# A change to a kernel

A Trainium2 kernel in raw Bass. Each change is traced through the code before it is run; then its result is given, and at the end why.

## The inputs

From the reference program:

~~~python
D_MODEL = 1024
BATCH = 1
SEQ = 512
DEPTH = 1
D_MIX = D_MODEL
D_HGRN = D_MIX // 2
HGRN_HEAD_DIM = 128
HGRN_HEADS = D_HGRN // HGRN_HEAD_DIM
HGRN_CHUNK = 64
D_ATTN = D_MIX - D_HGRN
ATTN_HEAD_DIM = 64
ATTN_HEADS = D_ATTN // ATTN_HEAD_DIM
DILATED_PATTERNS = ((128, 1), (512, 4), (2048, 16))
D_IN_PROJ = 4 * D_HGRN + 3 * D_ATTN
N_EXPERTS = 32
TOP_K = 4
D_EXPERT = D_MODEL
SWIGLU_ALPHA = 1.702
SWIGLU_LIMIT = 7.0
MOE_BLOCK = 128
NORM_EPS = 1e-6
kernel_name = 'hymba_hgrn2_dilated_moe_block'
_drawn_inputs = setup_inputs
def setup_inputs(seed: int = 0) -> dict:
    key = jax.random.key(seed)
    ks = jax.random.split(key, 16)
    f32 = jnp.float32
    nrm = lambda k, shape, scale: jax.random.normal(k, shape, f32) * scale
    return {
        'x': jax.random.normal(ks[0], (BATCH, SEQ, D_MODEL), f32),
        'norm1_g': 1.0 + nrm(ks[1], (DEPTH, D_MODEL), 0.02),
        'w_in': nrm(ks[2], (DEPTH, D_MODEL, D_IN_PROJ), D_MODEL ** -0.5),
        'hgrn_lb_logits': nrm(ks[3], (DEPTH + 1, D_HGRN), 0.5),
        'hgrn_norm_g': 1.0 + nrm(ks[4], (DEPTH, D_HGRN), 0.02),
        'attn_norm_g': 1.0 + nrm(ks[5], (DEPTH, D_ATTN), 0.02),
        'w_out': nrm(ks[6], (DEPTH, D_MIX, D_MODEL), D_MIX ** -0.5),
        'norm2_g': 1.0 + nrm(ks[7], (DEPTH, D_MODEL), 0.02),
        'router_w': nrm(ks[8], (DEPTH, D_MODEL, N_EXPERTS), D_MODEL ** -0.5),
        'router_b': nrm(ks[9], (DEPTH, N_EXPERTS), 0.01),
        'w_up': nrm(ks[10], (DEPTH, N_EXPERTS, D_MODEL, 2 * D_EXPERT), D_MODEL ** -0.5),
        'b_up': nrm(ks[11], (DEPTH, N_EXPERTS, 2 * D_EXPERT), 0.01),
        'w_down': nrm(ks[12], (DEPTH, N_EXPERTS, D_EXPERT, D_MODEL), D_EXPERT ** -0.5),
        'b_down': nrm(ks[13], (DEPTH, N_EXPERTS, D_MODEL), 0.01),
        'final_norm_g': 1.0 + nrm(ks[14], (D_MODEL,), 0.02),
    }
def setup_inputs(seed=0):
    import zlib
    import numpy as np
    out = dict(_drawn_inputs(seed))
    spreads = {}
    factors = {'hgrn_norm_g': 3.163, 'b_up': 8.0, 'b_down': 8.0, 'final_norm_g': 2.872}
    for name, (base, spread) in spreads.items():
        noise = np.random.default_rng([zlib.crc32(name.encode()), seed]).standard_normal(out[name].shape)
        drawn = base * np.exp(spread * noise) if base else spread * noise
        out[name] = __import__('jax').numpy.asarray(drawn.astype(out[name].dtype))
    for name, factor in factors.items():
        out[name] = (out[name] * factor).astype(out[name].dtype)
    return out
~~~

## The kernel

This version passes the check below. Parts that the changes do not touch are left out, as marked.

~~~python
import math
from contextlib import ExitStack
import numpy as np
import concourse.bass as bass
from concourse import mybir
F32 = mybir.dt.float32
F32R = mybir.dt.float32r
BF16 = mybir.dt.bfloat16
I32 = mybir.dt.int32
ALU = mybir.AluOpType
ACT = mybir.ActivationFunctionType
AX = mybir.AxisListType
P = 128
SEQ = 512
TT = SEQ // P
D = 1024
DK = D // P
# ... lines 18 to 23 left out
NE = 32
TOPK = 4
# ... lines 26 to 35 left out
UPC = DK
DNC = DK // 2
NC = UPC + DNC
LARGES = (NE - 4) // 2
STEP = P // 4
BIG, LESS = 3, 2
BLK = BIG * STEP
BIAS_ROWS = 3 * NE
QUARTER = D // 4
PEELED = 28
AFTER = PEELED
# ... lines 47 to 52 stand in the diff
    cols = {}
    cols["ident"] = (p == f) * 1.0
    cols["ones"] = np.ones((P, P))
    cols["before"] = (p < f) * 1.0
    cols["iota"] = np.broadcast_to(f, (P, P)) * 1.0
    blocks = []
    for delta in range(TT - 1, -1, -1):
        d = P * delta + p - f
        count = np.zeros((P, P))
        for window, dil in PATTERNS:
            count += (d >= 0) & (d % dil == 0) & (d // dil <= window // dil)
        blocks.append(np.where(count > 0, np.log(np.maximum(count, 1)) * DH ** 0.5, NEG))
    cols["pairs"] = np.concatenate(blocks, 1)
    cols["chunk_causal"] = ((p // CH == f // CH) & (p <= f)) * 1.0
    cols["chunk_go"] = np.broadcast_to((np.arange(SEQ) % CH != 0)[None, :], (P, SEQ)) * 1.0
# ... lines 68 to 79 stand in the diff
        at += a.shape[1]
    return np.concatenate(list(cols.values()), 1).astype(np.float32), where
def hybrid_moe_block(nc, x, norm1_g, w_in, lb_logits, hgrn_g, attn_g, w_out, norm2_g, router_w,
                     router_b, w_up, b_up, w_down, b_down, final_g, consts, out, where):
# ... lines 84 to 87 left out
    acc_dram = nc.dram_tensor("expert_rows", (SEQ + P, D), F32, kind="Internal").ap()
    normed_dram = nc.dram_tensor("normed_rows", (SEQ + P, D), F32, kind="Internal").ap()
    ctx = ExitStack()
    with ctx:
        sems = {}
        def S(name):
            if name not in sems:
                sems[name] = ctx.enter_context(nc.semaphore(name))
            return sems[name]
        top = [16512]
        def at(name, shape, dt=F32):
            size = int(np.prod(shape[1:])) * (2 if dt is BF16 else 4)
# ... lines 100 to 106 stand in the diff
            a, b = where[name]
            return C[:, a:b]
        ident, ones = cst("ident"), cst("ones")
        bias_up = at("bias_up_parts", [BIAS_ROWS, NF], BF16)
        bias_down = at("bias_down_parts", [BIAS_ROWS, D], BF16)
        pos_t = at("pos_t", [P, TT, NE + 2])
        vals_t = at("vals_t", [P, TT, NE + 2, 2])
        row_t = at("row_t", [P, NE + 2], I32)
        row_f = at("row_f", [P, NE + 2])
        row_s = at("row_twice", [P, NE + 2])
        gate_t = at("gate_t", [P, BIG, NE + 2])
        block_off = at("block_off", [P, MAXX])
        small = at("small", [P, 336])
        CNT = at("counts_i", [P, 2 * MAXX + 8], I32)
        rb_rows = at("rb_rows", [P, NE])
        shared = top[0]
        def over(name, shape, offset, dt=F32):
            return nc.alloc_sbuf_tensor_at(name, shape, dt, offset=offset)
        X = at("x_rows", [P, TT, D])
        ht0 = top[0]
        HT = at("h_T", [P, DK, SEQ])
# ... lines 128 to 173 left out
        H2 = over("h2_rows", [P, TT, D], v0 + 16384)
# ... lines 175 to 181 left out
        LG = over("router_work", [P, 8, TT * NE], oa0)
# ... lines 183 to 190 left out
        XQ = over("gathered_quarters", [P, BIG, QUARTER], xg0)
        xq = over("x_slots_turned", [P, BIG, DK, STEP], xg0 + 4096)
        xs = over("x_slots", [P, DK, BLK], xg0 + 4096)
        LN = over("lin", [P, BIG * 256], xg0 + 7168)
        GL = over("glu", [P, BIG, 256], xg0 + 7168)
        SG = over("sig", [P, BIG * 256], xg0 + 10240)
        As = over("a_slots", [P, BIG, 2 * DNC, STEP], xg0 + 13312)
        As_last = over("a_slots_last", [P, LESS, 2 * DNC, STEP], xg0 + 4096)
        SELT_last = over("token_sel_last", [P, SEQ], xg0, F32R)
        YP = over("y_parts", [P, 2, D], oa0, F32R)
        Y = over("y_rows", [P, D], oa0 + 4096)
        top[0] = hg0 + 49152
        sel0 = top[0]
        SEL = at("slot_sel", [P, TT, P])
        SEL1 = at("slot_sel_next", [P, TT, P])
        BSU = at("bias_sel_up", [BIAS_ROWS, STEP], BF16)
        BSD = at("bias_sel_down", [BIAS_ROWS, STEP], BF16)
        ID = at("expert_ids", [P, NE + 2], I32)
        ES = at("bias_row_at", [P, NE + 1])
# ... lines 210 to 216 stand in the diff
        order_work = over("order_work", [P, 8 * NE], oa0 + 4096)
        TW = over("turn_work", [P, TOPK, TT, NE], oa0 + 4096)
# ... lines 219 to 225 stand in the diff
        items = over("item_work", [P, MAXX, NE], sel0)
        itw = over("block_work", [P, 2 * TT, NE], oa0 + 8192)
        XF = over("expert_sums", [P, TT, D], pair_at[OVER_PAIR])
        GF = over("final_g_rows", [P, D], pair_at[OVER_PAIR + 2])
        YF = over("final_out", [P, TT, D], pair_at[OVER_PAIR + 1])
        PS = ctx.enter_context(nc.psum_tensor("psum", [P, 8, 512], F32))
# ... lines 232 to 248 left out
        key_col, rank, is_small, place = (small[0:NE, 112 + n:113 + n] for n in range(4))
# ... lines 250 to 308 left out
        U = PS[:, 0:BIG, :]
        Yp = PS[:, 4:6, :]
        T = PS[:, 6:8, :].rearrange("p b (k m) -> p (b k) m", m=P)
        Tflat = PS[:, 6:8, :].rearrange("p b f -> p (b f)")
# ... lines 313 to 318 stand in the diff
        t_full, t_free = S("t_full"), S("t_free")
        xs_ready = S("xs_ready")
        sel_ready, idxg_ready = S("sel_ready"), S("idxg_ready")
        slot_ready, turns_ready = S("slot_ready"), S("turns_ready")
        gathered, acc_added, idxs_ready, y_ready = S("gathered"), S("acc_added"), S("idxs_ready"), S("y_ready")
# ... lines 324 to 350 left out
            return Chunks(0, 0, UPC + NC * (p - 1))
        def over_chunks(j):
            return FurtherChunks(j, NC, NC * NE)
# ... lines 354 to 364 stand in the diff
        HALVES = BIGS = NE // 2
        MOVED = HALVES - 1
        X0, ROWS, X1 = range(3)
# ... lines 368 to 375 left out
        def rows_before(p):
            return 1 + sum(groups(q) for q in range(2, p + 1))
        def d_of_chunk(row, k):
            return row[:, k:k + (P - 1) * DK + 1:DK]
        def quarter(j):
            return slice(j * STEP, (j + 1) * STEP)
        block = ctx.enter_context(nc.Block())
        @block.sync
        def _(sp):
# ... lines 385 to 387 left out
            sp.dma_start(C[:, 0:2 * P], consts[:, 0:2 * P]).then_inc(S("c_in"), 16)
            sp.dma_start(vec_rows[0:8, :], norm1_g.rearrange("o (k p) -> (o k) p", p=P)).then_inc(S("vec_in"), 16)
            sp.dma_start(vec_rows[8:16, :], lb_logits.rearrange("r (k p) -> (r k) p", p=P)).then_inc(S("vec_in"), 16)
            sp.dma_start(vec_rows[16:20, :], hgrn_g.rearrange("o (k p) -> (o k) p", p=P)).then_inc(S("vec_in"), 16)
            sp.dma_start(vec_rows[20:24, :], attn_g.rearrange("o (k p) -> (o k) p", p=P)).then_inc(S("vec_in"), 16)
# ... lines 393 to 399 stand in the diff
                if 3 <= c < 3 + TT + 1:
                    sp.dma_start(acc_dram[(c - 3) * P:(c - 2) * P, :], ZR[:, :]).then_inc(S("zeros_out"), 16)
# ... lines 402 to 419 left out
            def load_pair(q, n, m, e):
# ... lines 421 to 423 left out
                if kind == "up":
                    src = w_up[bass.ds(e, 1), c * P:(c + 2) * P, :].rearrange("e (p t) n -> p (e t n)", t=2)
                else:
                    src = w_down[bass.ds(e, 1), 2 * c * P:2 * (c + 2) * P, :].rearrange("e (p t) n -> p (e t n)", t=4)
                sp.dma_start(pair_raw[q.slot(m) // 2][:, :], src).then_inc(raw_landed[q.slot(m) // 2], 16)
            def step(q, e_up, e_down):
                for n in range(0, NC, 2):
# ... lines 431 to 436 stand in the diff
            full(sp, "oT", 3)
            sp.dma_start(G2[:, :], norm2_g.to_broadcast([P, D])).then_inc(S("g2_in"), 16)
            load_pair(SECOND, 0, 0, 1)
            norv = normed_dram[0:SEQ, :].rearrange("(t p) d -> p t d", p=P)
            for i in range(TT):
# ... lines 442 to 446 left out
                sp.dma_start(norv[:, i, :], H2[:, i, :]).then_inc(S(f"normed_out{i}"), 16)
# ... lines 448 to 451 left out
            def expert_at(n):
                return sp.value_load(ID[0:1, bass.ds(n, 1)], min_val=0, max_val=NE - 1)
            sp.wait_ge(ids_ready, 1)
            for p in range(2, PEELED):
                step(step_chunks(p), expert_at(p), expert_at(p - 1))
            for p in range(AFTER, NE):
                step(step_chunks(p), expert_at(p), expert_at(p - 1))
# ... lines 459 to 465 stand in the diff
                sp.dma_start(XF[:, i, :], accv[:, i, :]).then_inc(S(f"xf_in{i}"), 16)
            sp.wait_ge(S("blocks_known"), 1)
            nx = sp.value_load(CNT[0:1, 0:1], min_val=0, max_val=len(TURNS))
            sp.wait_ge(S("xf_added"), TT)
            for turn, (first, end) in enumerate(TURNS):
                with sp.If(nx > turn):
                    sp.wait_ge(S("items_ready"), 1)
                    with sp.Fori(first, end) as j:
                        ex = sp.value_load(CNT[0:1, bass.ds(j + MAXX, 1)], min_val=0, max_val=NE - 1)
# ... lines 475 to 484 left out
        def _(pool):
            pool.memset(warm[:, 0:1], 1.0).then_inc(S("warm"), 1)
            pool.memset(ZR[:, :], 0.0).then_inc(S("zero_rows"), 1)
            for m in range(4):
                n, k = m // 2, m % 2 * 2
                pool.wait_ge(S("w_out_high"), m + 1)
                pool.tensor_tensor(WOL[:, 1, n, k:k + 2, :], Wb[:, 1, n, k:k + 2, :], WOH[:, n, k:k + 2, :].bitcast(F32),
                                   ALU.subtract).then_inc(S("w_out_low"), 1)
            def gather(g, col):
                pool.sem_inc(S("rows_wanted"), 1)
                pool.tensor_copy(IDXG[0:BLK, 0:1], row_t[0:BLK, bass.ds(col, 1)]).then_inc(idxg_ready, 1)
                pool.wait_ge(idxg_ready, g + 1)
                pool.sem_inc(S("gathers_begun"), 1)
                pool.indirect_dma_start(XG[:, :], None, normed_dram, bass.IndirectOffsetOnAxis(IDXG[:, 0:1], 0),
                                        bounds_check=None, oob_is_err=False).then_inc(gathered, 16)
            def gather_quarters(p):
                pool.wait_ge(gathered, rows_before(p - 1) * 16)
                if p == 2:
                    pool.wait_ge(t_full, X1 + 1)
# ... lines 504 to 506 left out
                pool.tensor_copy(IDXQ[:, 0:groups(p)], row_q[:, 0:groups(p), bass.ds(expert_at(p), 1)].rearrange("p g o -> p (g o)")
                                 ).then_inc(S("idxq_ready"), 1)
                pool.wait_ge(S("idxq_ready"), p - 1)
                pool.sem_inc(S("gathers_begun"), 1)
                for g in range(groups(p)):
                    pool.indirect_dma_start(XQ[:, g, :], None, normed_dram.rearrange("r (j f) -> (r j) f", j=4),
# ... lines 513 to 525 stand in the diff
            for i in range(TT):
                pool.wait_ge(S(f"normed_out{i}"), 16)
            pool.wait_ge(t_free, ROWS + 1)
            pool.sem_inc(idxg_ready, 2)
            pool.indirect_dma_start(XG[:, :], None, normed_dram, bass.IndirectOffsetOnAxis(IDXG[:, 0:1], 0),
                                    bounds_check=None, oob_is_err=False).then_inc(gathered, 16)
# ... lines 532 to 535 left out
            gather_quarters(3)
            def moe_step(moved, ahead):
                if moved.n == BIG:
# ... lines 539 to 545 stand in the diff
                pool.wait_ge(S(f"xf_in{i}"), 16)
                pool.tensor_tensor(X[:, i, :], X[:, i, :], XF[:, i, :], ALU.add).then_inc(S("xf_added"), 1)
            pool.wait_ge(S("blocks_known"), 1)
# ... lines 549 to 570 left out
        def _(act):
# ... lines 572 to 582 left out
            act.activation(XN[:, 2, :], X[:, 2, :], ACT.Copy, scale=r1[:, 2:3]).then_inc(S("xn_third"), 1)
            def w_high(c):
# ... lines 585 to 591 left out
                act.activation(dst, WPR[:, c % 2, :, :], ACT.Copy).then_inc(S("w_in_high"), 1)
# ... lines 593 to 595 left out
            for k in range(DK):
                full(act, "hT", k)
                act.activation(HX[:, k, :], bank("hT", k), ACT.Copy, scale=g1c[:, k:k + 1]).then_inc(S("h_high"), 1)
# ... lines 599 to 606 left out
            for h in range(HH):
                w_high(8 + h)
                full(act, "q", h)
                act.activation(Q[:, h, :], bank("q", h), ACT.Copy).then_inc(free_sem("q", h), 1)
# ... lines 611 to 618 left out
            for j in range(4):
                full(act, "v", j)
                act.activation(V[:, j, :], bank("v", j), ACT.Copy).then_inc(free_sem("v", j), 1)
            def projected(h, j):
# ... lines 623 to 626 left out
                else:
                    buf = {"aq": AQ, "ak": AK, "av": AV}[g]
                    act.activation(buf[:, j, :], bank(g, j), ACT.Copy).then_inc(free_sem(g, j), 1)
# ... lines 630 to 647 left out
            for h in range(AH):
# ... lines 649 to 662 left out
                if h in W_OUT_AFTER:
# ... lines 664 to 671 left out
                    act.activation(WOH[:, n, k:k + 2, :], Wb[:, 1, n, k:k + 2, :], ACT.Copy).then_inc(S("w_out_high"), 1)
# ... lines 673 to 677 left out
            for j in range(4):
                full(act, "oT", j)
                act.activation(OTH[:, j, :], bank("oT", j), ACT.Copy, scale=agc[:, j:j + 1]).then_inc(S("attn_high"), 1)
            def silu(q, n, up_chunks_end):
# ... lines 682 to 684 left out
                lin, sig = (b[:, 0:n * 256].rearrange("p (m t f) -> p m t f", t=4, f=STEP) for b in (LN, SG))
                act.activation(lin, Uflat[:, 0:2 * n, :, :, 1], ACT.Copy, bias=1.0 / ALPHA, scale=1.0 / ALPHA).then_inc(lin_ready, 1)
                act.activation(sig, Uflat[:, 0:2 * n, :, :, 0], ACT.Silu, scale=ALPHA).then_inc(u_free, 1)
            def expert_at(n):
                return act.value_load(ID[0:1, bass.ds(n, 1)], min_val=0, max_val=NE - 1)
            def y_highs(n, column, banks, part):
                for j in range(4):
                    for g in range(n):
                        ins = act.activation(YP[quarter(g), part, j * 256:(j + 1) * 256], banks[quarter(j), g, :], ACT.Copy,
                                             scale=gate_t[quarter(j), g, bass.ds(column, 1)])
                    ins.then_inc(y_high, 1)
# ... lines 696 to 702 stand in the diff
                        ins = act.activation(Y[quarter(g), j * 256:(j + 1) * 256], Yp2[r, g, :], ACT.Copy,
                                             scale=gate_t[r, g, bass.ds(column, 1)])
                ins.then_inc(y_ready, 1)
            def outputs(q, down_chunks_end):
                if q.n == BIG:
                    y_rows(q.nth, expert_at(q.expert), down_chunks_end)
                else:
                    act.wait_ge(chunk_used, down_chunks_end)
                    if not isinstance(q.nth, int) or q.nth:
                        act.wait_ge(added, q.nth * MOVES)
                    y_highs(LESS, expert_at(q.expert), Yp2, 0)
            def bias_row(buf, row, done):
                act.activation(buf[:, :], ones[0:BIAS_ROWS, 0:STEP], ACT.Copy, scale=row).then_inc(done, 1)
            def of_expert(e):
                return cst("expert_row")[0:BIAS_ROWS, bass.ds(e, 1)]
            def of_place(n):
                return ES[0:BIAS_ROWS, bass.ds(n, 1)]
# ... lines 720 to 725 left out
            def router_half(i, n):
# ... lines 727 to 729 left out
                act.activation(H2T[:, i % 2, 4 * n:4 * n + 4, :], bank("h2T", i, n).rearrange("p (k m) -> p k m", m=P),
                               ACT.Copy).then_inc(free_sem("h2T", i, n), 1)
            full(act, "xa", 2 * TT - 1)
            act.wait_ge(S("c_rest"), 16)
            bias_row(BSU, of_expert(0), bsu_ready)
            for i in range(TT):
                for n in range(2):
                    freed(act, "x2", i, n)
                    c = slice(n * 512, (n + 1) * 512)
                    act.activation(H2[:, i, c], X[:, i, c], ACT.Square, accum_out=ss2[:, i, n:n + 1]).then_inc(S("ss2"), 1)
                    if i and n == 0:
                        router_half(i - 1, 1)
                act.wait_ge(S("mean_eps"), 5 + i)
                root(act, r2[:, i:i + 1], mean2[:, i:i + 1])
            router_half(TT - 1, 1)
# ... lines 745 to 754 stand in the diff
            silu(0, groups(0), FIRST.count(UPC))
            act.wait_ge(ids_ready, 1)
            moe_step(1, SECOND, None, groups(1))
            act.wait_ge(S("turn_gates"), 1)
            for p in range(2, PEELED):
                moe_step(p, step_chunks(p), Place(p - 2), groups(p))
            for p in range(AFTER, NE):
                moe_step(p, step_chunks(p), Place(p - 2), groups(p))
            act.wait_ge(chunk_used, END.count(1 - DNC))
# ... lines 764 to 770 stand in the diff
            nx = act.value_load(CNT[0:1, 0:1], min_val=0, max_val=len(TURNS))
            more = act.value_load(CNT[0:1, 1:2], min_val=0, max_val=MAXX)
            for turn, (first, end) in enumerate(TURNS):
                with act.If(nx > turn):
                    with act.Fori(first, end) as j:
                        act.wait_ge(S("items_ready"), 1)
                        ex = act.value_load(CNT[0:1, bass.ds(j + MAXX, 1)], min_val=0, max_val=NE - 1)
                        bias_row(BSU, of_expert(ex), bsu_ready)
                        bias_row(BSD, of_expert(ex), bsd_ready)
                        silu(j + NE, BIG, over_chunks(j).count(UPC))
                        act.wait_ge(chunk_used, over_chunks(j).count(NC))
                        act.wait_ge(added, (j + MOVED) * MOVES)
                        y_highs(BIG, 0, Yp2, 0)
# ... lines 784 to 791 left out
        def _(dve):
            link_count = [0]
            def link(ins):
                link_count[0] += 1
                ins.then_inc(S("dve_link"), 1)
                dve.wait_ge(S("dve_link"), link_count[0])
# ... lines 798 to 839 left out
            for k in range(DK):
                dve.wait_ge(S("h_high"), k + 1)
                dve.scalar_tensor_tensor(HL[:, k, :], bank("hT", k), g1c[:, k:k + 1], HX[:, k, :].bitcast(F32),
                                         ALU.mult, ALU.subtract).then_inc(free_sem("hT", k), 1)
# ... lines 844 to 847 left out
            dve.tensor_tensor(lbe[:, 4:8], lbc[:, 4:8], lbm, ALU.subtract).then_inc(S("lb_shifted"), 1)
# ... lines 849 to 890 left out
            def decays(h):
# ... lines 892 to 895 left out
                link(dve.tensor_tensor_scan(B[:, :], cst("chunk_go"), F[:, h, :], 0.0, ALU.mult, ALU.add))
# ... lines 897 to 899 left out
                dve.tensor_tensor(chunked(DE[:, :]), end, bc, ALU.subtract).then_inc(S("decays"), 1)
                dve.tensor_tensor(chunked(DD[:, :]), bc, mid, ALU.subtract).then_inc(S("decays"), 1)
# ... lines 902 to 910 left out
            dve.wait_ge(S("c_rest"), 16)
# ... lines 912 to 1024 left out
            for j in range(4):
                dve.wait_ge(S("attn_high"), j + 1)
                dve.scalar_tensor_tensor(OTL[:, j, :], bank("oT", j), agc[:, j:j + 1], OTH[:, j, :].bitcast(F32),
                                         ALU.mult, ALU.subtract).then_inc(free_sem("oT", j), 1)
# ... lines 1029 to 1049 left out
            def choose(t):
# ... lines 1051 to 1062 left out
                dve.scalar_tensor_tensor(LG[:, 2, tile], logit, fourth, LG[:, 4, tile], ALU.is_gt, ALU.add).then_inc(S("selected"), 1)
# ... lines 1064 to 1079 left out
                    normed(i)
            choose(TT - 1)
            normed(TT - 1)
# ... lines 1083 to 1090 stand in the diff
            link(dve.tensor_copy(counts, bank("pos")[:, TT * NE:TT * NE + NE]))
            def slot_values():
                link(dve.tensor_scalar(pos_t[:, :, 0:NE], lgv(5), -1.0, None, ALU.add))
                link(dve.tensor_tensor(vals_t[:, :, 0:NE, 0:1].rearrange("p t e o -> p t (e o)"), spread(cst("tok"), NE), pos_t[:, :, 0:NE], ALU.subtract))
            def gates():
                dve.wait_ge(S("lg_exp"), 1)
                link(dve.tensor_tensor(LG[:, 1, :], LG[:, 1, :], LG[:, 2, :], ALU.mult))
# ... lines 1098 to 1100 left out
            def order_experts():
                link(dve.scalar_tensor_tensor(key_row, counts, float(NE), cst("iota")[:, 0:NE], ALU.mult, ALU.subtract))
                link(dve.tensor_copy(twice[0:NE, :].rearrange("p (a e) -> p a e", a=4), ident[0:NE, 0:NE].unsqueeze(1).broadcast_to([NE, 4, NE])))
                link(dve.tensor_tensor(diag[0:NE, :], key_row[0:NE, :], ident[0:NE, 0:NE], ALU.mult))
                link(dve.tensor_reduce(key_col, diag[0:NE, :], AX.X, ALU.add))
# ... lines 1106 to 1113 stand in the diff
                link(dve.tensor_scalar(perm[0:NE, :], cst("iota")[0:NE, 0:NE + 1], place, None, ALU.is_equal))
                dve.tensor_scalar(diag[0:NE, :], ident[0:NE, 0:NE], is_small, None, ALU.mult).then_inc(order_ready, 1)
            def ordered():
# ... lines 1117 to 1120 left out
                dve.tensor_scalar(ID[:, 0:NE], Yflat[:, 0:NE], float(SEQ), None, ALU.add).then_inc(ids_ready, 1)
            last = small[:, 128:160]
            def further_blocks():
                ext, cnt = small[:, 96:128], small[:, 160:192]
                link(dve.scalar_tensor_tensor(cnt, cut_row[:, :], float(STEP), counts, ALU.mult, ALU.add))
                link(dve.tensor_scalar(ext, cnt, float(BLK), None, ALU.is_gt))
                for k in range(2, FURTHER + 1):
                    link(dve.scalar_tensor_tensor(ext, cnt, float(k * BLK), ext, ALU.is_gt, ALU.add))
                link(dve.tensor_tensor_scan(last, ones[:, 0:NE], ext, 0.0, ALU.mult, ALU.add))
                turns = ext[:, 0:len(TURNS)]
                link(dve.tensor_scalar(turns, cst("turn_from"), last[:, NE - 1:NE], None, ALU.is_lt))
                link(dve.tensor_reduce(cnt[:, 0:1], turns, AX.X, ALU.add))
                link(dve.tensor_tensor(turns, turns, cst("turn_size"), ALU.mult))
# ... lines 1134 to 1152 left out
            def block_values():
# ... lines 1154 to 1160 left out
                link(dve.tensor_tensor(vals_t[:, :, 0:NE, 0:1].rearrange("p t e o -> p t (e o)"), spread(cst("tok"), NE), place_of, ALU.subtract))
                dve.tensor_copy(CNT[:, MAXX:2 * MAXX], itf[:, :]).then_inc(S("items_ready"), 1)
            def make_sel(col, offset=None):
                for i in range(TT):
                    p_col = pos_t[:, i, bass.ds(col, 1)]
                    if offset is None:
                        ins = dve.tensor_scalar(SEL[:, i, :], cst("iota"), p_col, None, ALU.is_equal)
                    else:
                        ins = dve.tensor_scalar(SEL[:, i, :], cst("iota"), p_col, offset, ALU.subtract, ALU.is_equal)
                    ins.then_inc(sel_ready, 1)
            def gate_rows(src, cols):
                for g in range(BIG):
                    for j in range(4):
                        ins = dve.tensor_copy(gate_t[j * STEP:(j + 1) * STEP, g, cols], src[g * STEP:(g + 1) * STEP, :])
                return ins
            def slot_rows(use, col):
                dve.wait_ge(t_full, use + 1)
                dump = cst("dump_row")[:, 0:1]
                dve.tensor_tensor(row_f[:, bass.ds(col, 1)], Tflat[:, 0:1], dump, ALU.add)
                dve.tensor_tensor(row_t[:, bass.ds(col, 1)], Tflat[:, 0:1], dump, ALU.add).then_inc(slot_ready, 1)
# ... lines 1181 to 1187 stand in the diff
                link(dve.tensor_tensor_scan(LG[:, 4, :], cst("tile_go"), sel, 0.0, ALU.mult, ALU.add))
                link(dve.tensor_tensor(LG[:, 4, :], LG[:, 4, :], sel, ALU.mult))
                grid = TW.rearrange("p k t e -> p k (t e)")
                turn = cst("iota")[:, 1:1 + TOPK].unsqueeze(2).broadcast_to([P, TOPK, TT * NE])
                link(dve.tensor_tensor(grid, LG[:, 4, :].unsqueeze(1).broadcast_to([P, TOPK, TT * NE]), turn, ALU.is_equal))
                for n in range(2):
                    for k in range(TOPK):
                        dve.tensor_tensor(TB[:, k, :, :, n:n + 1].rearrange("p t e o -> p t (e o)"), TW[:, k, :, :],
                                          vals_t[:, :, 0:NE, n:n + 1].rearrange("p t e o -> p t (e o)"), ALU.mult)
                dve.tensor_tensor(TP.rearrange("p k t e -> p k (t e)"), grid, pos.unsqueeze(1).broadcast_to([P, TOPK, TT * NE]), ALU.mult
                                  ).then_inc(S("turn_values"), 1)
# ... lines 1199 to 1210 stand in the diff
                for g in range(LESS):
                    for half in range(2):
                        dve.tensor_scalar(row_s[quarter(2 * half + g), 0:NE], rows[quarter(g), 0:NE, 0], dump[quarter(g), :], None, ALU.add)
                for g in range(BIG):
                    for j in range(4):
                        ins = dve.tensor_scalar(row_q[quarter(j), g, :], rows[quarter(g), 0:NE, 0], 4.0,
                                                cst("dump_quarter")[quarter(g), j:j + 1], ALU.mult, ALU.add)
                ins.then_inc(S("quarter_rows"), 1)
                gate_rows(rows[:, 0:NE, 1], slice(0, NE)).then_inc(S("turn_gates"), 1)
                for t in range(TT):
                    ins = dve.tensor_scalar(tokens[:, t * P:(t + 1) * P], cst("iota"), float(t * P), None, ALU.add)
                link(ins)
            def x_rows(use, n):
                dve.wait_ge(t_full, use + 1)
                dve.tensor_copy(xs[:, :, 0:n * STEP], T[:, :, 0:n * STEP]).then_inc(t_free, 1)
            def x_turned(p, up_chunks_end):
                dve.wait_ge(gathered, rows_before(p) * 16)
                dve.wait_ge(chunk_used, up_chunks_end)
                n = groups(p)
# ... lines 1230 to 1244 left out
            def y_lows(q, n, column, banks, part):
                for j in range(4):
                    dve.wait_ge(y_high, q * 4 + (j + 1))
                    c = slice(j * 256, (j + 1) * 256)
                    for g in range(n):
                        low = YP[quarter(g), 1, c] if n == BIG else YP[quarter(LESS + g), part, c]
                        ins = dve.scalar_tensor_tensor(low, banks[quarter(j), g, :], gate_t[quarter(g), g, bass.ds(column, 1)],
                                                       YP[quarter(g), part, c].bitcast(F32), ALU.mult, ALU.subtract)
                    if j % 2:
                        ins.then_inc(y_low, 1)
            def token_sels(n, column, sel):
                rows, row = (slice(0, BLK), row_f) if n == BIG else (slice(0, P), row_s)
                dve.tensor_scalar(sel[rows, :], tokens[rows, :], row[rows, bass.ds(column, 1)], None, ALU.is_equal).then_inc(token_sel, 1)
# ... lines 1258 to 1264 left out
                    add_part(by_tile(m), banks[m % len(banks)]).then_inc(added, 1)
            def expert_at(n):
                return dve.value_load(ID[0:1, bass.ds(n, 1)], min_val=0, max_val=NE - 1)
# ... lines 1268 to 1274 stand in the diff
                        ins = dve.tensor_scalar(Y[quarter(g), j * 256:(j + 1) * 256], Yp2[r, g, :],
                                                gate_t[r, g, bass.ds(column, 1)], None, ALU.mult)
                ins.then_inc(y_ready, 1)
            def outputs(q, down_chunks_end, banks):
                if q.n == BIG:
                    y_rows(q.nth, expert_at(q.expert), down_chunks_end)
                else:
                    y_lows(q.nth, LESS, expert_at(q.expert), Yp2, 0)
                    add_moved(q.nth, banks)
            def moe_step(p, q, moved, before, n, n_next, also=()):
                if moved is not None:
                    outputs(moved, q.count(0), MOVE_BANKS)
                if before.n == LESS:
                    token_sels(LESS, expert_at(before.expert), SELT)
# ... lines 1289 to 1295 left out
                    blocks()
                dve.wait_ge(chunk_used, q.count(NC))
                a_rows(p, n, As)
# ... lines 1299 to 1309 stand in the diff
            turn_values()
            turn_sels()
            dve.wait_ge(chunk_used, FIRST.count(UPC))
            x_rows(X1, groups(1))
            turn_rows()
            swiglu(0, groups(0))
            a_rows(0, groups(0), As)
            moe_step(1, SECOND, None, Place(0), groups(1), groups(2))
            blocks_in = {2: (further_blocks, block_starts), 3: (block_offsets, block_values)}
            for p in range(2, PEELED):
                moe_step(p, step_chunks(p), Place(p - 2), Place(p - 1), groups(p), groups(p + 1), blocks_in.get(p, ()))
            for p in range(AFTER, NE):
                moe_step(p, step_chunks(p), Place(p - 2), Place(p - 1), groups(p), groups(p + 1) if p < NE - 1 else None)
# ... lines 1323 to 1325 left out
            last_column = expert_at(NE - 1)
            y_lows(HALVES - 2, LESS, expert_at(NE - 2), Yp2, 0)
            token_sels(LESS, last_column, SELT_last)
            y_lows(HALVES - 1, LESS, last_column, Yp_last, 1)
# ... lines 1330 to 1364 left out
        def _(pe):
# ... lines 1366 to 1393 left out
            def project(g, j):
                c = 4 * GORDER.index(g) + j
                rows = g in ("v", "av")
                pe.wait_ge(S("w_in_low"), c - j + 4 if rows else c + 1)
# ... lines 1398 to 1445 left out
            def hgrn_outputs(h):
# ... lines 1447 to 1450 left out
                for i in range(TT):
                    pe.matmul(o[:, i, :], A[:, b, i, :], V[:, i, h * P:(h + 1) * P], start=(i == 0), stop=False,
                              skip_group_check=True)
                for c in range(1, NCH):
                    r = slice(c % 4 * CH, (c % 4 + 1) * CH)
                    ins = pe.matmul(o[r, c // 4, :], QB[:, b, c * CH:(c + 1) * CH], ST[:, c, :], start=False, stop=(c == NCH - 1),
                                    skip_group_check=True)
# ... lines 1458 to 1577 left out
            def select(n, use, col):
                pe.wait_ge(sel_ready, n * TT + TT)
                pe.wait_ge(t_free, use)
# ... lines 1581 to 1583 left out
                ins.then_inc(t_full, 1)
            def next_rows():
                pe.wait_ge(sel_ready, 2 * TT)
                pe.wait_ge(t_free, ROWS)
                for i in range(TT):
                    ins = pe.matmul(Tflat[:, 0:2], SEL1[:, i, :], vals_t[:, i, 1:3, 0], start=(i == 0), stop=(i == TT - 1))
                ins.then_inc(t_full, 1)
# ... lines 1591 to 1603 left out
            def x_transposed(g, use, n):
                pe.wait_ge(gathered, g * 16)
                pe.wait_ge(t_free, use)
                pe.sem_inc(S("row_turns"), 1)
                rows = n * STEP
                for k in range(DK):
                    ins = pe.transpose(T[:, k, 0:rows], d_of_chunk(XG[0:rows, :], k), ident[0:rows, 0:rows])
                ins.then_inc(t_full, 1)
# ... lines 1612 to 1622 left out
            def up_chunk(q, c, n, turned=False):
                if c % 2 == 0:
                    pe.wait_ge(raw_landed[q.slot(c) // 2], q.landed(c))
                w = raw[q.slot(c)]
                for g in range(n):
                    slots = xq[:, g, c, :] if turned else xs[:, c, quarter(g)]
                    for j in range(4):
                        ins = pe.matmul(U[quarter(j), g, :], slots, up_columns(w, j), start=False, stop=(c == UPC - 1))
                ins.then_inc(chunk_used, 1)
            def down_bias(p, n, y_free, banks=Yp2):
# ... lines 1633 to 1636 left out
                for g in range(n):
                    for j in range(4):
                        pe.matmul(banks[quarter(j), g, :], BSD[:, :], bias_down[:, j * 256:(j + 1) * 256], start=(g % 2 == 0), stop=False,
                                  skip_group_check=True)
# ... lines 1641 to 1669 left out
            def moe_step(p, q, moved, n_before, n, n_next):
                up_bias(p, n)
                if p == 1:
                    pe.wait_ge(t_free, X1 + 1)
                else:
                    pe.wait_ge(xs_ready, p - 1)
                for c in range(UPC):
                    up_chunk(q, c, n, p > 1)
                    if moved is not None and moved.n == LESS and 3 <= c < 7:
                        move(moved.nth, moved.nth, LESS, 2 * c - 6, MOVE_BANKS)
                        move(moved.nth, moved.nth, LESS, 2 * c - 5, MOVE_BANKS)
# ... lines 1681 to 1684 left out
                elif moved.n == LESS:
                    y_free = added, moved.nth * MOVES + MOVES
                else:
                    y_free = y_ready, moved.nth * 2 + 2
                down_bias(p - 1, n_before, y_free)
                for c in range(DNC):
                    down_chunk(q, UPC + c, c, n_before)
# ... lines 1692 to 1708 stand in the diff
                    x_transposed(1, X1, groups(1))
            turns()
            moe_step(1, SECOND, None, groups(0), groups(1), groups(2))
            for p in range(2, PEELED):
                moe_step(p, step_chunks(p), Place(p - 2), groups(p - 1), groups(p), groups(p + 1))
            for p in range(AFTER, NE):
                moe_step(p, step_chunks(p), Place(p - 2), groups(p - 1), groups(p), groups(p + 1) if p < NE - 1 else None)
            down_bias(NE - 1, LESS, (t_free, OVER), Yp_last)
            for c in range(DNC):
                if c == 2:
                    pe.wait_ge(u_free, NE)
                    pe.wait_ge(token_sel, HALVES - 1)
                    pe.wait_ge(y_low, 2 * HALVES - 2)
# ... lines 1722 to 1724 left out
                down_chunk(END, c, c, LESS, As_last, Yp_last)
            pe.wait_ge(token_sel, HALVES)
            for m in range(MOVES):
                if m % TT == 0:
                    pe.wait_ge(y_low, 2 * HALVES - 1 + m // TT)
# ... lines 1730 to 1734 left out
            for turn, (first, end) in enumerate(TURNS):
                with pe.If(nx > turn):
                    with pe.Fori(first, end) as j:
# ... lines 1738 to 1745 left out
                        pe.wait_ge(t_free, j * 2 + (OVER + 2))
# ... lines 1747 to 1754 left out
def kernel(**inputs):
# ... lines 1756 to 1760 left out
    consts, where = shape_constants()
# ... lines 1762 to 1768 left out
~~~

## The check

Each version is built for the chip and then run in the instruction-level simulator with its race detector on. The run must end, and the outputs must be finite and agree with the reference within bounds. A version can fail by a data race, a semaphore race, a deadlock, NaN or inf, wrong values, a read of memory that it has not written, or a refusal by the build. The simulator fills memory that was never written with NaN and refuses most reads of bytes that still belong to an earlier tile.

## Change 1, to the kernel above

~~~diff
--- before.py
+++ after.py
@@ -47,6 +47,10 @@
 OVER_PAIR = 3
 MOVES = 2 * TT
 FURTHER = -(-(SEQ + STEP) // BLK) - 1
+def rank_of_slot():
+    s = np.arange(STEP)
+    inner = s // 4 + 8 * np.array([0, 2, 1, 3])[s % 4]
+    return np.concatenate([inner + g * STEP for g in range(BIG)] + [np.arange(BLK, P)])
 def shape_constants():
     p = np.arange(P)[:, None]
     f = np.arange(P)[None, :]
@@ -68,12 +72,13 @@
     cols["tile_go"] = np.broadcast_to((np.arange(TT * NE) % NE != 0)[None, :], (P, TT * NE)) * 1.0
     cols["free"] = np.concatenate([p >= 2, np.where(p < 2, p, 0)], 1) * 1.0
     cols["tok"] = P * np.arange(TT)[None, :] + p - SEQ
-    cols["dump_row"] = np.concatenate([SEQ + p, 0 * p], 1)
-    cols["dump_quarter"] = TOPK * (SEQ + p) + np.arange(4)[None, :]
+    cols["dump_row"] = np.concatenate([SEQ + p, SEQ + rank_of_slot()[:, None]], 1)
+    cols["dump_quarter"] = 4 * (SEQ + rank_of_slot()[:, None]) + np.arange(4)[None, :]
     cols["expert_row"] = (p % NE == np.arange(NE + 2)[None, :]) * 1.0
     cols["item"] = np.broadcast_to(np.arange(MAXX)[None, :], (P, MAXX)) * 1.0
     cols["turn_from"] = np.broadcast_to(np.array([a for a, _ in TURNS])[None, :], (P, len(TURNS))) * 1.0
     cols["turn_size"] = np.broadcast_to(np.array([b - a for a, b in TURNS])[None, :], (P, len(TURNS))) * 1.0
+    cols["slot_rank"] = np.broadcast_to(rank_of_slot()[None, :], (P, P)) * 1.0
     at, where = 0, {}
     for name, a in cols.items():
         where[name] = (at, at + a.shape[1])
@@ -100,7 +105,7 @@
             t = nc.alloc_sbuf_tensor_at(name, shape, dt, offset=top[0])
             top[0] += -(-size // 32) * 32
             return t
-        CW = max(b for _, b in where.values())
+        CW = where["slot_rank"][0]
         c0 = top[0]
         C = at("shape_consts", [P, CW])
         def cst(name):
@@ -210,7 +215,7 @@
         cut_row = at("cut_row", [P, NE])
         itf2 = at("item_small", [P, MAXX])
         IDXG = at("gather_rows", [P, 1], I32)
-        IDXS = at("scatter_rows", [P, 1], I32)
+        IDXS = at("scatter_rows", [P, BIG], I32)
         row_q = at("row_quarters", [P, BIG, NE], I32)
         IDXQ = at("gather_quarters", [P, BIG], I32)
         assert top[0] <= nc.sbuf_usable_end, (top[0], nc.sbuf_usable_end)
@@ -219,7 +224,8 @@
         TP = over("turn_pos_work", [P, TOPK, TT, NE], oa0 + 6144)
         TA = over("turn_sel", [P, TOPK, TT, BLK], oa0)
         spent = c0 + 4 * where["pairs"][0]
-        assert where["chunk_go"][1] - where["pairs"][0] >= 1024
+        assert where["chunk_go"][1] - where["pairs"][0] >= 1024 + P
+        slot_rank = over("slot_ranks", [P, P], spent + 4096)
         TB = over("turn_vals", [P, TOPK, TT, NE, 2], spent)
         tokens = over("token_numbers", [P, SEQ], spent)
         SELT = over("token_sel", [P, SEQ], spent + 2048, F32R)
@@ -313,6 +319,7 @@
         Uflat = PS[:, 0:BIG, :].rearrange("p b (m f t two) -> p (b m) t f two", m=2, t=4, two=2)
         Yflat = PS[:, 4:6, :].rearrange("p b f -> p (b f)")
         Yp2 = Yflat.rearrange("p (g f) -> p g f", f=256)
+        Xp = Tflat.rearrange("p (g f) -> p g f", f=QUARTER)
         Yp_last = Tflat.rearrange("p (g f) -> p g f", f=256)
         raw_landed = [S(f"raw_landed{s}") for s in range(RAW // 2)]
         chunk_used = S("chunk_used")
@@ -354,11 +361,11 @@
         FIRST, SECOND, END = Chunks(0, 0, 0), step_chunks(1), step_chunks(NE)
         assert OVER_PAIR * 2 >= NC * NE % RAW
         def groups(p):
-            return BIG if p < 3 or (p % 2 == 0 and p < NE - 2) else LESS
+            return BIG if p < 2 or (p % 2 == 1 and p < NE - 1) else LESS
         def nth(p):
             if groups(p) == BIG:
-                return p if p < 2 else p // 2 + 1
-            return p - (NE - HALVES) if p >= NE - 2 else (p - 3) // 2
+                return p if p < 2 else (p + 1) // 2
+            return p - (NE - HALVES) if p >= NE - 2 else (p - 2) // 2
         class Place:
             def __init__(self, p):
                 self.n, self.nth, self.expert = groups(p), nth(p), p
@@ -393,7 +400,7 @@
             sp.dma_start(vec_rows[24:32, :], norm2_g.rearrange("o (k p) -> (o k) p", p=P)).then_inc(S("vec_in"), 16)
             for c in range(4 * len(GORDER)):
                 if c == 2:
-                    sp.dma_start(C[:, 2 * P:], consts[:, 2 * P:]).then_inc(S("c_rest"), 16)
+                    sp.dma_start(C[:, 2 * P:], consts[:, 2 * P:CW]).then_inc(S("c_rest"), 16)
                     sp.dma_start(rb_rows[:, :], router_b.to_broadcast([P, NE])).then_inc(S("rb_in"), 16)
                     sp.wait_ge(S("zero_rows"), 1)
                     sp.dma_start(normed_dram[SEQ:SEQ + P, :], ZR[:, :]).then_inc(S("zeros_out"), 16)
@@ -431,6 +438,7 @@
                     load_pair(q, n, n, e_up if n < UPC else e_down)
             load_pair(FIRST, 6, 6, 0)
             freed(sp, "gT", HH - 1)
+            sp.dma_start(slot_rank[:, :], consts[:, CW:CW + P]).then_inc(S("slot_rank_in"), 16)
             for n in range(0, 6, 2):
                 load_pair(FIRST, n, n, 0)
             sp.wait_ge(S("attn_read"), AH)
@@ -459,7 +467,7 @@
             e31 = expert_at(NE - 1)
             for n in range(UPC, NC, 2):
                 load_pair(END, n, n - UPC, e31)
-            sp.wait_ge(acc_added, BIGS * 16)
+            sp.wait_ge(acc_added, BIGS * BIG * 16)
             sp.wait_ge(chunk_used, step_chunks(NE - 1).count(0))
             accv = acc_dram[0:SEQ, :].rearrange("(t p) d -> p t d", p=P)
             for i in range(TT):
@@ -513,13 +521,17 @@
                                             bass.IndirectOffsetOnAxis(IDXQ[:, g:g + 1], 0),
                                             bounds_check=4 * SEQ - 1, oob_is_err=False).then_inc(gathered, 16)
             def scatter(q):
-                pool.tensor_copy(IDXS[0:BLK, 0:1], row_t[0:BLK, bass.ds(expert_at(q.expert), 1)]).then_inc(idxs_ready, 1)
+                column = expert_at(q.expert)
+                for g in range(BIG):
+                    ins = pool.tensor_copy(IDXS[0:STEP, g:g + 1], row_t[quarter(g), bass.ds(column, 1)])
+                ins.then_inc(idxs_ready, 1)
                 pool.wait_ge(y_ready, q.nth * 2 + 2)
                 pool.wait_ge(idxs_ready, q.nth + 1)
                 pool.sem_inc(S("scatters_begun"), 1)
-                pool.indirect_dma_start(acc_dram, bass.IndirectOffsetOnAxis(IDXS[0:BLK, 0:1], 0), Y[0:BLK, :], None,
-                                        compute_op=ALU.add, bounds_check=SEQ - 1, oob_is_err=False).then_inc(acc_added, 16)
-                pool.wait_ge(acc_added, q.nth * 16 + 16)
+                for g in range(BIG):
+                    pool.indirect_dma_start(acc_dram, bass.IndirectOffsetOnAxis(IDXS[0:STEP, g:g + 1], 0), Y[quarter(g), :], None,
+                                            compute_op=ALU.add, bounds_check=SEQ - 1, oob_is_err=False).then_inc(acc_added, 16)
+                pool.wait_ge(acc_added, (q.nth + 1) * BIG * 16)
             def expert_at(n):
                 return pool.value_load(ID[0:1, bass.ds(n, 1)], min_val=0, max_val=NE - 1)
             pool.wait_ge(S("zeros_out"), 16 * (TT + 2))
@@ -539,7 +551,7 @@
                     scatter(moved)
                 if ahead is not None:
                     gather_quarters(ahead.expert)
-            for p in range(2, NE - 1):
+            for p in range(2, NE):
                 moe_step(Place(p - 2), Place(p + 2) if p + 2 < NE else None)
             pool.wait_ge(added, (MOVED - 1) * MOVES)
             for i in range(TT):
@@ -696,7 +708,7 @@
             def y_rows(nth, column, down_chunks_end):
                 act.wait_ge(chunk_used, down_chunks_end)
                 if not isinstance(nth, int) or nth:
-                    act.wait_ge(acc_added, nth * 16)
+                    act.wait_ge(acc_added, nth * BIG * 16)
                 for g in range(BIG):
                     for j in range(2):
                         r = quarter(j)
@@ -745,10 +757,6 @@
             act.activation(warm[:, 3:4], warm[:, 0:1], ACT.Exp).then_inc(S("tables"), 1)
             act.wait_ge(S("lg_shifted"), 1)
             act.activation(LG[:, 1, :], LG[:, 1, :], ACT.Exp).then_inc(S("lg_exp"), 1)
-            for t in range(TT):
-                act.wait_ge(S(f"normed_out{t}"), 16)
-            act.wait_ge(t_full, X0 + 1)
-            act.activation(xs[:, 0:4, :], T[:, 0:4, 0:BLK], ACT.Copy).then_inc(S("x0_upper"), 1)
             act.activation(warm[:, 2:3], warm[:, 0:1], ACT.Silu).then_inc(S("tables"), 1)
             act.wait_ge(chunk_used, 1)
             bias_row(BSU, of_expert(1), bsu_ready)
@@ -764,7 +772,7 @@
             bias_row(BSD, of_place(NE - 1), bsd_ready)
             outputs(Place(NE - 2), END.count(0))
             last_column = expert_at(NE - 1)
-            act.wait_ge(acc_added, BIGS * 16)
+            act.wait_ge(acc_added, BIGS * BIG * 16)
             act.wait_ge(chunk_used, END.count(DNC))
             y_highs(LESS, last_column, Yp_last, 1)
             act.wait_ge(S("blocks_known"), 1)
@@ -1083,8 +1091,9 @@
             full(dve, "pos")
             dve.wait_ge(S("selected"), TT)
             link(dve.scalar_tensor_tensor(LG[:, 5, :], bank("pos")[:, 0:TT * NE], 1.0, LG[:, 2, :], ALU.add, ALU.mult))
+            dve.wait_ge(S("slot_rank_in"), 16)
             for i in range(TT):
-                dve.tensor_scalar(SEL[:, i, :], cst("iota"), LG[:, 5, i * NE:i * NE + 1], -1.0, ALU.subtract, ALU.is_equal
+                dve.tensor_scalar(SEL[:, i, :], slot_rank[:, :], LG[:, 5, i * NE:i * NE + 1], -1.0, ALU.subtract, ALU.is_equal
                                   ).then_inc(sel_ready, 1)
             largest = top8[:, :, 0:1].broadcast_to([P, TT, NE])
             dve.tensor_tensor(lgv(1), lgv(0), largest, ALU.subtract).then_inc(S("lg_shifted"), 1)
@@ -1106,8 +1115,8 @@
                 link(dve.tensor_scalar(diag[0:NE, 2:NE], key_row[0:NE, 2:NE], key_col, None, ALU.is_gt))
                 link(dve.tensor_reduce(rank, diag[0:NE, 2:NE], AX.X, ALU.add))
                 link(dve.tensor_scalar(is_small, rank, float(LARGES), cst("free")[0:NE, 0:1], ALU.is_ge, ALU.mult))
-                link(dve.tensor_scalar(place, rank, 2.0, 2.0, ALU.mult, ALU.add))
-                link(dve.scalar_tensor_tensor(place, is_small, -float(2 * LARGES - 1), place, ALU.mult, ALU.add))
+                link(dve.tensor_scalar(place, rank, 2.0, 3.0, ALU.mult, ALU.add))
+                link(dve.scalar_tensor_tensor(place, is_small, -float(2 * LARGES + 1), place, ALU.mult, ALU.add))
                 link(dve.scalar_tensor_tensor(rank, is_small, -float(2 * NE), rank, ALU.mult, ALU.add))
                 link(dve.scalar_tensor_tensor(place, rank, float(2 * NE + 2), place, ALU.add, ALU.min))
                 link(dve.tensor_scalar(place, place, cst("free")[0:NE, 0:1], cst("free")[0:NE, 1:2], ALU.mult, ALU.add))
@@ -1181,7 +1190,7 @@
                 gate_rows(Tflat[:, 1:2], slice(0, 1)).then_inc(t_free, 1)
             def next_rows():
                 dve.wait_ge(t_full, ROWS + 1)
-                dve.tensor_tensor(IDXG[:, 0:1], Tflat[:, 0:1], cst("dump_row")[:, 0:1], ALU.add).then_inc(t_free, 1)
+                dve.tensor_tensor(IDXG[:, 0:1], Tflat[:, 0:1], cst("dump_row")[:, 1:2], ALU.add).then_inc(t_free, 1)
             def turn_values():
                 sel, pos = LG[:, 2, :], LG[:, 7, :]
                 link(dve.tensor_scalar(pos, LG[:, 5, :], -1.0, None, ALU.add))
@@ -1199,12 +1208,12 @@
                 dve.wait_ge(S("turn_values"), 1)
                 link(dve.tensor_reduce(turn_pos, TP.rearrange("p k t e -> p (k t) e"), AX.X, ALU.add))
             def turn_sels():
-                dve.tensor_tensor(TA.rearrange("p k t m -> p (k t) m"), cst("iota")[:, 0:BLK].unsqueeze(1).broadcast_to([P, TOPK * TT, BLK]),
+                dve.tensor_tensor(TA.rearrange("p k t m -> p (k t) m"), slot_rank[:, 0:BLK].unsqueeze(1).broadcast_to([P, TOPK * TT, BLK]),
                                   spread(turn_pos, BLK), ALU.is_equal).then_inc(S("turn_sels"), 1)
             def turn_rows():
                 dve.wait_ge(S("turn_rows"), 1)
                 rows = Yflat[0:BLK, 512:512 + 2 * NE].rearrange("p (e two) -> p e two", two=2)
-                dump = cst("dump_row")[:, 0:1]
+                dump = cst("dump_row")[:, 1:2]
                 dve.tensor_copy(row_t[:, NE:NE + 2], dump.broadcast_to([P, 2]))
                 dve.tensor_scalar(row_t[0:BLK, 0:NE], rows[:, 0:NE, 0], dump[0:BLK, :], None, ALU.add).then_inc(turns_ready, 1)
                 dve.tensor_scalar(row_f[0:BLK, 0:NE], rows[:, 0:NE, 0], dump[0:BLK, :], None, ALU.add)
@@ -1268,7 +1277,7 @@
             def y_rows(nth, column, down_chunks_end):
                 dve.wait_ge(chunk_used, down_chunks_end)
                 if not isinstance(nth, int) or nth:
-                    dve.wait_ge(acc_added, nth * 16)
+                    dve.wait_ge(acc_added, nth * BIG * 16)
                 for g in range(BIG):
                     for j in range(2, 4):
                         r = quarter(j)
@@ -1299,11 +1308,13 @@
             order_experts()
             slot_values()
             for i in range(TT):
-                dve.tensor_scalar(SEL1[:, i, :], cst("iota"), pos_t[:, i, 1:2], None, ALU.is_equal).then_inc(sel_ready, 1)
+                dve.tensor_scalar(SEL1[:, i, :], slot_rank[:, :], pos_t[:, i, 1:2], None, ALU.is_equal).then_inc(sel_ready, 1)
             for i in range(TT):
                 dve.wait_ge(S(f"normed_out{i}"), 16)
             dve.wait_ge(t_full, X0 + 1)
-            dve.tensor_copy(xs[:, 4:DK, :], T[:, 4:DK, 0:BLK]).then_inc(t_free, 1)
+            for g in range(BIG):
+                ins = dve.transpose(xq[:, g, :, :], Xp[:, g, :].rearrange("p (i k) -> p k i", k=DK))
+            ins.then_inc(t_free, 1)
             ordered()
             next_rows()
             gates()
@@ -1692,17 +1703,16 @@
             for i in range(TT):
                 pe.wait_ge(sel_ready, i + 1)
                 pe.wait_ge(S("h2_rows"), i + 1)
-                for k in range(DK):
-                    ins = pe.matmul(T[:, k, 0:BLK], d_of_chunk(H2[:, i, :], k), SEL[:, i, 0:BLK], start=(i == 0 and k % 4 == 0),
-                                    stop=(i == TT - 1), skip_group_check=True)
+                for g in range(BIG):
+                    for j in range(4):
+                        ins = pe.matmul(Xp[quarter(j), g, :], SEL[:, i, quarter(g)], H2[:, i, j * QUARTER:(j + 1) * QUARTER],
+                                        start=(i == 0 and g % 2 == 0), stop=(i == TT - 1), skip_group_check=True)
             ins.then_inc(t_full, 1)
             order()
             up_bias(0, groups(0))
-            pe.wait_ge(S("x0_upper"), 1)
+            pe.wait_ge(t_free, X0 + 1)
             for c in range(UPC):
-                if c == 4:
-                    pe.wait_ge(t_free, X0 + 1)
-                up_chunk(FIRST, c, groups(0))
+                up_chunk(FIRST, c, groups(0), True)
                 if c == 0:
                     next_rows()
                 if c == 5:
~~~

### Trace

1. The hunks in order.
- `rank_of_slot`, `dump_row`, `dump_quarter`, `slot_rank`: host constants.
- `CW` and `slot_rank = over(..., spent + 4096)`: constants SBUF.
- `IDXS` becomes [P, BIG].
- `Xp`: a view of PSUM banks 6 and 7.
- `groups`/`nth`: parity of large and small steps.
- sp: constants load cut at `CW`, new `slot_rank_in` DMA, `acc_added` total.
- Pool: scatter in three quarters, and a loop to `NE`.
- ACT: `acc_added` scaled by BIG, `x0_upper` block removed.
- DVE: `SEL`, `SEL1`, `TA` compare with `slot_rank`; `place` formula; column 1 of `dump_row`; transposes into `xq`.
- PE: expert 0's rows selected into `Xp`, chunk loop with `turned=True`.

2. Is `rank_of_slot` a permutation that keeps quarters? `s // 4` is 0..7 and the second term is 0, 16, 8 or 24, so it covers 0..31 once. Groups add 32 and 64; slots 96..127 are the identity. The first 64 slots still hold ranks 0..63, as a LESS block needs.

3. Do row numbers still cancel? `vals_t` is token - SEQ - pos. Slot s has pos = rank(s), and the dump is SEQ + rank(s), so the sum is the token. An empty slot gives at least SEQ. `next_rows` and `turn_rows` use column 1; `dump_quarter` uses 4 × the same. `slot_rows` keeps column 0, but its selector `make_sel` keeps `iota`, so the further blocks are self-consistent. `SEL` tests slot_rank - (pos+1) == -1; an unselected 0 never matches. Any unseen reader of the old zero column is left out.

4. Does `slot_rank` clobber live bytes? `spent` words 0..1023 hold `TB`, or `tokens` and `SELT`. Words 1024..1151 are the last 128 words of `chunk_go` (512 + 128 + 512 = 1152 meets the assert). `decays` reads `chunk_go`. The DMA stands after `freed(sp, "gT", HH - 1)`. The lines that free `gT` are left out; names such as `hT`, `oT` and `h2T` mark transposes, and an index per HGRN head suggests the last head's gated output, which follows its linked scan. The printed lines show no contradiction.
The readers wait `slot_rank_in` 16 first. `SEL1` and `turn_sels` come later on the same DVE stream, and `TB` ends at byte 4096. The DRAM column `CW` is `where["slot_rank"][0]`, the last entry, 128 wide. `C` keeps its old size, and `IDXS` at 12 bytes still rounds to 32.

5. The first selection. `Xp[quarter(j), g, :]` has 32 partitions and 256 words: g = 0, 1 in bank 6, g = 2 in bank 7. At i = 0, g = 0 starts on all four quadrants, clearing the bank's bits. g = 1 has no start, finds clear bits and overwrites. g = 2 starts bank 7. From i = 1 to 3 all add. This is the shared-bank idiom the Trainium skill's PSUM page gives: first flag only once per bank × quadrant, disjoint columns. K = 128, M = 32, with the output at partition 32j, is the shape of `up_chunk`.

6. Does the transpose give the right layout? Input `p (i k) -> p k i`: partition 32j+s, element i*8+k is column 256j + 8i + k. A 32×32 block transpose gives `xq[32j+i, g, k, s]` = column 8(32j+i)+k of slot s. `d_of_chunk` takes k + 8p: equal. Source PSUM fp32, one tensor input, output SBUF: legal by the access table. `xq` and `xs` occupy the same 3072 bytes.

7. Ordering around it. DVE waits all four `normed_out` and `t_full` X0+1 = 1, transposes, and increments `t_free` on the last one. PE waits `t_free` 1 before chunk 0. PE `order()` comes before that wait, but its `order_ready` inputs are issued in `order_experts`, before the DVE transposes, so no cycle appears. PE `next_rows` waits `t_free` 1 and reuses bank 6 after the reads.
ACT lost its `normed_out` waits. Its next writes near H2 are `silu(0)` into `LN`, held by `chunk_used` at FIRST.count(UPC), which follows PE's `t_free` wait, which follows DVE's `normed_out` waits. No printed wait on `x0_upper` remains.

8. Counts for the new parity. BIG: 0, 1, 3, 5, ..., 29, which is 16 = `BIGS`; nth(3) = 2, nth(5) = 3, nth(29) = 15. LESS: 2, 4, ..., 30, 31, also 16; nth(2) = 0, nth(28) = 13, nth(30) = 14, nth(31) = 15. Consecutive.

9. `place`: large rank 0 gives 3, rank 13 gives 29. Small: 2r + 3 - 29; rank 14 gives 2, rank 28 gives 30, rank 29 gives 32. The min with rank - 64 + 66 leaves 2 and 30 and turns 32 into 31. For large ranks the bound is at least 66. All places 2..31 are met once.

10. Moves and banks. PE moves expert p-2 in step p when it is LESS, so p is even, from 4 to 30, and step p is itself LESS: up output uses two groups, the same pairing as with the odd parity. `y_free` in odd steps is `y_ready` nth*2+2; for moved = 29 that is 32, produced in DVE/ACT step 31. The tail waits `token_sel` 15 (experts 2..30) and `y_low` 30: met.
Could SELT be rewritten early? At p = 5, DVE's `y_rows(3)` first waits for step 4's chunks, which follow expert 2's moves.

11. Y and YP overlap: Y is YP part 1. Normal LESS steps write part 0 only. The last expert uses part 1 after `acc_added` BIGS*BIG*16 = 768; the scatter of expert 29 runs because the Pool loop now reaches p = 31. Its `y_ready` of 32 is raised in step 31 by both engines, ACT and DVE; on ACT that precedes the wait.

12. The scatter. Each adds 3 × 16 = 48. The first waits 48, expert 3 (nth 2) waits 144, the last 768; `y_rows` waits nth × 48. No later scatter starts before all 48 land, so no partial count is met by the wrong increment. Are the three concurrent accumulates hazardous? The Trainium skill warns about accumulates to the same bytes; tokens of one block are distinct rows, and empty slots exceed `SEQ - 1` and are dropped. A detector that treats each indirect write as the whole `acc_dram` would object; nothing printed says it does.

13. `IDXS[0:STEP, g:g+1]` from `row_t[quarter(g)]`: Pool copies from start partitions 0, 32, 64 into 0. Starts are quadrant-aligned; whether Pool may shift partitions the Trainium skill does not say outright, though it speaks of a Pool instruction reading another core's partitions. Only the third copy increments, but each core takes instructions in order and completion needs all eight cores, so the earlier two are finished. The rewrite waits for `acc_added`.

14. Weighing. Counts, layout and orders close. The riskiest new access is the trio of accumulates on `acc_dram`, closed by distinct tokens and `pool.wait_ge(acc_added, (q.nth + 1) * BIG * 16)`; next are the Pool partition shift and the `chunk_go` overwrite behind `freed(sp, "gT", HH - 1)`. The forecast is a pass.

Verdict before the run: it passes the check (chance of passing: 75 in 100).

### Result

The version failed with a data race.

~~~text
RaceCondition: Serialization hazard (Pool instruction with Q7 core 2 reading SBUF partitions 32-47 then Pool instruction with Q7 core 0 reading SBUF partitions 32-47): the earlier instruction completes at semaphore $133 >= 96 and engine Pool has only waited for $133 >= 48 when the current instruction issues; two Q7 cores both reading, or both writing, the same 16 SBUF partitions at the same time can corrupt data and hang the Pool engine (seen on trn2 hardware). Make the Pool engine wait for the earlier instruction's completion before it issues the current one.
Earlier instruction:
I-2264 :  PL DMACopy out=[dt.float32@gathered_quarters_122_set+512:[[768, 128], [1, 256]]] in=[dt.float32@normed_rows_set:[[256, 2560], [1, 256]], dt.int32@gather_quarters_144_set+2:[[3, 128], [1, 1]], R[Pool_val_2047_2262]] queue=qPoolDynamic mode=Copy oob_is_err=False cce_op=AluOpType.bypass single_packet=False ant_dge_precooked=False  update:S[gathered]+=16
Current instruction:
I-2279 :  PL TensorCopy out=[dt.int32@scatter_rows_142_set+1:[[3, 32], [1, 1]]] in=[dt.int32@row_t_54_set:R[Pool_tmp_2284][[34, 32], [1, 1]]] 
~~~

## Trying a fix

The earlier instruction is the third gather of `gather_quarters(3)`: `XQ` offset 512, `IDXQ` column 2. `rows_before(3)` is 1 + 2 + 3, hence `gathered` 96; that function waited only for `rows_before(2)` * 16 = 48. Step 2 then scatters expert 0, and the new copy for g = 1 reads `row_t[quarter(1), ...]`. Cores count from the operand's start, so core 0 reads partitions 32-47 while core 2 may still read them of `IDXQ`. The old copy started at partition 0 and kept each core on its own partitions. Step 13 examined completion of the copies, not gathers in flight. The scatter of expert p-2 follows gathers through p+1, so a repair by a wait must cover those, capped at expert 31. The next `gather_quarters` waits for that count anyway; waiting before the copies keeps the three scatters. g = 2 has the same slip.

~~~diff
--- before.py
+++ after.py
@@ -522,4 +522,5 @@
                                             bounds_check=4 * SEQ - 1, oob_is_err=False).then_inc(gathered, 16)
             def scatter(q):
+                pool.wait_ge(gathered, rows_before(min(q.expert + 3, NE - 1)) * 16)
                 column = expert_at(q.expert)
                 for g in range(BIG):
~~~

For expert 0 the wait is 96, exactly the count named; for expert 29 the cap gives `rows_before(31)`, so no count exceeds the gathers issued, and all were issued before the scatter, which excludes a new deadlock. The copies themselves use cores 0 and 1 on separate source quarters and are waited through `idxs_ready`. The remaining risk is what this fault hid: three accumulating scatters in flight on `acc_dram`, or a later step's counts. A pass is likelier than not. Chance of passing: 77 in 100.

The patched version passed the check.

The run confirms that waiting for the gathers in flight before the three copies is enough for the check; it was not run on a chip. This is a cure: the patched version keeps the three scatters and gives up the overlap of the copies with those gathers. "The next `gather_quarters` waits for that count anyway" fails for expert 29: at p = 31 `ahead` is None, so no `gather_quarters` follows.

## Why change 1 failed

The deciding rule comes from the message: two Q7 cores must not both read, or both write, the same 16 SBUF partitions at the same time. The copy from `row_t[0:BLK]` started at partition 0, so each core stayed on its own partitions without a wait on the gathers. The patched version adds that wait. The hazard is real on trn2; neither version was run on a chip.

The trace in hindsight. Step 13 is where it went wrong. It saw the copies "start partitions 0, 32, 64 into 0" and asked only whether Pool may shift partitions and whether the three copies finish together. It never worked out which core reads which source partitions, nor set the copies against the Pool instruction before them.

The printed code had both: `gather_quarters(3)` directly before the loop, whose gathers read `IDXQ[:, g:g + 1]` over all partitions, and the wait in it, which leaves out its own gathers.

Step 14 listed "the Pool partition shift" as a risk but gave no line that closes it, so its sentence that counts, layout and orders close is false for the orders. Step 12's suspicion about the three concurrent accumulates was rightly not made a fault: the patched version keeps those lines and passes. The counts in steps 8 to 10 recount correctly.

To carry over. When a change gives a Pool compute instruction an operand that starts off partition 0, map each Q7 core from that start and compare it with the Pool instructions before and after it, index reads of indirect DMAs included.
